# A change to a kernel

A Trainium2 kernel in raw Bass. Each change is traced through the code before it is run; then its result is given, and at the end why.

## The inputs

From the reference program:

~~~python
D_MODEL = 1024
BATCH = 1
SEQ = 128
DEPTH = 2
DEC_BATCH = 1
DEC_SEQ = 512
PAST_LEN = 128
GRID_W = 64
ATTN_WIDTH = 512
N_HEADS = 8
N_KV_HEADS = 2
HEAD_DIM = 64
GQA = N_HEADS // N_KV_HEADS
ROPE_THETA = 10000.0
ROT_PAIRS = HEAD_DIM // 4
Q_BLOCK = 128
SSM_WIDTH = 512
SSM_HEADS = 8
SSM_HEAD_DIM = 64
SSM_GROUPS = 2
SSM_STATE = 64
CONV_W = 5
CHUNK = 128
N_EXPERTS = 16
EC_FACTOR = 2
EXPERT_FF = 1024
EPS = 1e-6
MIX_WIDTH = ATTN_WIDTH + SSM_WIDTH
Q_DIM = N_HEADS * HEAD_DIM
KV_DIM = N_KV_HEADS * HEAD_DIM
BC_DIM = SSM_GROUPS * SSM_STATE
CONV_DIM = SSM_WIDTH + 2 * BC_DIM
IN_DIM = Q_DIM + 2 * KV_DIM + CONV_DIM + SSM_WIDTH + 2 * SSM_HEADS
SPLITS = (Q_DIM, Q_DIM + KV_DIM, Q_DIM + 2 * KV_DIM, Q_DIM + 2 * KV_DIM + CONV_DIM,
          Q_DIM + 2 * KV_DIM + CONV_DIM + SSM_WIDTH)
kernel_name = "hybrid_attn_ssd_ec_diffusion_step"
~~~

The reference program's inputs, by name, type and shape:

~~~text
x_prompt: float32 [1, 128, 1024]
x_sample: float32 [1, 512, 1024]
cache_k: float32 [1, 2, 128, 2, 64]
cache_v: float32 [1, 2, 128, 2, 64]
state_ssm: float32 [1, 2, 2, 8, 64, 64]
c: float32 [1, 1024]
c_ctx: float32 [1024]
norm1: float32 [2, 1024]
norm2: float32 [2, 1024]
ada_w: float32 [2, 1024, 6144]
ada_b: float32 [2, 6144]
w_in: float32 [2, 1024, 2064]
conv_w: float32 [2, 5, 768]
conv_b: float32 [2, 768]
q_norm: float32 [2, 64]
k_norm: float32 [2, 64]
A_log: float32 [2, 2, 8]
dt_bias: float32 [2, 2, 8]
d_skip: float32 [2, 8]
ssm_norm: float32 [2, 512]
w_out: float32 [2, 1024, 1024]
w_router: float32 [2, 1024, 16]
w_gate: float32 [2, 16, 1024, 1024]
w_up: float32 [2, 16, 1024, 1024]
w_down: float32 [2, 16, 1024, 1024]
~~~

## The kernel

This version passes the check below. Parts that the changes do not touch are left out, as marked.

~~~python
from contextlib import ExitStack
import numpy as np
import concourse.bass as bass
from concourse import mybir
F32 = mybir.dt.float32
F32R = mybir.dt.float32r
I32 = mybir.dt.int32
U32 = mybir.dt.uint32
ALU = mybir.AluOpType
ACT = mybir.ActivationFunctionType
AX = mybir.AxisListType
P = 128
D = 1024
KD = D // P
LAYERS = 2
CTX, LAT = 128, 512
TOK = CTX + LAT
NT = TOK // P
HD = 64
HEADS, KVH = 8, 2
GQ = HEADS // KVH
# ... lines 22 to 28 left out
EXP = 16
CAP_L, CAP_C = 64, 16
SLOT = CAP_L + CAP_C
GRP = 32
# ... lines 33 to 35 left out
PAD = 3 * GRP
MAIN = 768
REST = 256
# ... lines 39 to 45 left out
CL = CW + LAT
# ... lines 47 to 50 left out
def build(nc, x_prompt, x_sample, cache_k, cache_v, state, vrows, bparams, rope, ada_first, ada_rest, w_in, w_out,
          w_router, w_exp, x_res, new_k, new_v, new_h):
    ctx = ExitStack()
    with ctx:
# ... lines 55 to 58 left out
        RA = sb("RA", [P, NT * D])
        ident = sb("ident", [P, P])
# ... lines 61 to 94 left out
        idx_g = sb("idx_g", [SLOT, 1], I32)
# ... lines 96 to 106 left out
        RC = tb("RC", [P, NT * D])
# ... lines 108 to 111 left out
        xe = sb("xe", [P, KD, PAD])
        hdT = sb("hdT", [P, KD, PAD])
        ada1 = sb("ada1", [P, KD, 2 * D])
        PS = ctx.enter_context(nc.psum_tensor("PS", [P, 8 * 512], F32))
        def bank(b, n=512):
            return PS[:, b * 512:b * 512 + n]
        x_t = RA[:, :].rearrange("p (t d) -> p t d", t=NT)
# ... lines 119 to 129 left out
        g1b = RE[:, 0:2 * D].rearrange("p (s d) -> p s d", s=2)
        junk = RE[:, 2 * D:3 * D]
        optmp = RF[:, 0:D]
        halves = RA[:, :].rearrange("p (t c) -> p t c", t=NT)
# ... lines 134 to 138 left out
        qtmp = [a.rearrange("p (h d) -> p h d", h=HEADS) for a in (RA[:, 4096:4352], RA[:, 4352:4608], RE[:, 3200:3456], RE[:, 3456:3712])]
# ... lines 140 to 149 left out
        Gm = [halves[:, 2 + i, 0:512].rearrange("p (r g c) -> p r g c", r=2, g=2) for i in range(2)]
        xskip = arena[:, 5120:6144].rearrange("p (r c) -> p r c", r=2)
        ytmp2 = arena[:, W_Q:W_Q + 1024].rearrange("p (r c) -> p r c", r=2)
        xw = [arena[:, 4096 + 1024 * i:5120 + 1024 * i] for i in range(4)]
# ... lines 154 to 160 stand in the diff
        wb = RE[0:HROW + EXP, HALF:2 * HALF]
        topv = RE[0:HROW + EXP, 2 * HALF:2 * HALF + CAP_L]
        mrg = RE[0:EXP, 2 * HALF + CAP_L:2 * HALF + 4 * CAP_L].rearrange("p (i c) -> p i c", i=3)
        lgT = RF[:, 0:TOK]
        xs_early = [arena[:, t * D:(t + 1) * D] for t in range(4)] + [arena[:, W_Q:W_Q + D]]
        oneh = arena[0:SLOT, W_Q + D:W_Q + D + TOK]
        junk0 = arena[:, W_Q + 2 * D:W_Q + 3 * D]
        primes = []
        class Signal:
            def __init__(self, name, per, unit=1, primed=False):
                self.sem = ctx.enter_context(nc.semaphore(name))
                self.per, self.unit = per, unit
                self.one = int(primed)
                if primed:
                    primes.append(self.sem)
            def at(self, l, n):
                return l * (self.per * self.unit) + (n * self.unit + self.one)
        class Chain:
# ... lines 179 to 183 left out
            def link(self, ins):
                self.n += 1
                ins.then_inc(self.sem, 1)
# ... lines 187 to 193 left out
        vec_in = Signal("vec_in", 2, 16)
# ... lines 195 to 208 left out
        vec_ps = Signal("vec_ps", 1)
# ... lines 210 to 311 left out
        idx_rdy = Signal("idx_rdy", EXP + 2)
        idxs_rdy = Signal("idxs_rdy", EXP)
        held = Signal("held", 2 * EXP + 1, primed=True)
# ... lines 315 to 327 stand in the diff
        g2_rdy = Signal("g2_rdy", 1)
        TG_PS, TG_DVE, TG_ACT = (0, 10, 15), (0, 5, 8), (0, 5, 7)
        def unit(u):
# ... lines 331 to 335 left out
        xT_view = PS[:, 3072:4096].rearrange("p (b c) -> p b c", b=2)[:, :, 0:4 * SLOT].rearrange("p b (j s) -> p b j s", s=SLOT)
# ... lines 337 to 341 left out
        def place(n):
# ... lines 343 to 346 left out
        def _(sp):
# ... lines 348 to 370 left out
            for l in range(LAYERS):
# ... lines 372 to 381 left out
                if l:
                    sp.wait_ge(landed.sem, landed.at(l, 0) - 1)
                    sp.dma_start(arena[:, 0:4 * D].rearrange("p (t d) -> p t d", d=D), x_res[0:4 * P, :].rearrange("(t p) d -> p t d", p=P)
# ... lines 385 to 389 left out
                if l:
                    sp.wait_ge(dn_used.sem, dn_used.at(l, 0))
# ... lines 392 to 422 left out
                def down_parts(E):
                    for j in range(2):
                        sp.wait_ge(dn_used.sem, 2 * E + j)
# ... lines 426 to 475 left out
        def _(pe):
            mm = nc.tensor.matmul
            def vectors_turned(l):
                pe.wait_ge(vec_in.sem, vec_in.at(l, 2))
                nc.tensor.transpose(bank(0, VROWS), vr[0:VROWS, :], ident[0:VROWS, 0:VROWS]).then_inc(vec_ps.sem, 1)
            def first_modulation(l, chunks):
                for c in chunks:
                    if c % 2 == 0:
                        pe.wait_ge(ada_in[c // 2].sem, ada_in[c // 2].at(l, 1))
                    for q in range(4):
                        last = mm(PS[32 * q:32 * q + 2, 512:1024], silc[:, c, :], ada1[:, c, q * 512:(q + 1) * 512],
                                  start=(c == 0), stop=(c == KD - 1), skip_group_check=True)
                if c == KD - 1:
                    last.then_inc(ada_used.sem, 1)
            def first_rows(l):
# ... lines 491 to 493 left out
                for i in range(4):
                    last = nc.tensor.transpose(PS[:, 512 + i * P:512 + (i + 1) * P], mrows[:, i * P:(i + 1) * P], ident[:, :])
                last.then_inc(mod_ps.sem, 1)
            def last_rows_spread(l):
                pe.wait_ge(oh_rdy.sem, oh_rdy.at(l - 1, 1))
                for t in range(NT):
                    if t >= 3:
                        pe.wait_ge(x_add.sem, x_add.at(l - 1, t - 2))
                    for h in range(2):
                        o = last_rows(t) + 512 * h
                        last = mm(PS[:, o:o + 512], oneh[:, t * P:(t + 1) * P], ys[:, h * 512:(h + 1) * 512], start=True, stop=True)
# ... lines 505 to 507 left out
            def transpose_groups(l, groups):
                for g in groups:
# ... lines 510 to 512 left out
                    for i in range(4):
                        t, j = (0, 4 * g + i) if g < 2 else (1 + i, g - 2)
                        if i == 0 and g in (0, 2):
                            pe.wait_ge(xn_rdy.sem, xn_rdy.at(l, NT if g else 1))
                        src = xs_early[t] if l else x_t[:, t, :]
                        last = nc.tensor.transpose(bank(group_bank(l, g))[:, i * P:(i + 1) * P], src[:, j * P:(j + 1) * P], ident[:, :])
                    last.then_inc(tg_ps.sem, 1)
# ... lines 520 to 528 stand in the diff
                last.then_inc(xT_ps.sem, 1)
            def gate_up(l, e, E):
                pe.wait_ge(xe_rdy.sem, l * (EXP + 1) + (e + 1))
                for k in range(KD):
# ... lines 533 to 551 stand in the diff
                for k in range(KD):
                    if k % 4 == 0:
                        pe.wait_ge(ew_in[4 + k // 4].sem, E * 16 + 16)
                    w = down_weights(k)
                    flags = dict(stop=(k == KD - 1), skip_group_check=True)
                    first = k == 0
                    tok = lambda grp: hdT[:, k, GRP * grp:GRP * (grp + 1)]
                    for q in range(3):
                        mm(PS[GRP * q:GRP * (q + 1), 1536:2048], tok(q), w[:, 0:512], start=first, **flags)
                    for grp in range(2):
                        mm(PS[96:P, 1536 + grp * REST:1536 + (grp + 1) * REST], tok(grp), w[:, MAIN:D],
                           start=first and grp == 0, **flags)
                    for q in range(3):
                        mm(PS[GRP * q:GRP * (q + 1), 2048:2304], tok(q), w[:, 512:MAIN], start=first, **flags)
                    last = mm(PS[96:P, 2048:2304], tok(2), w[:, MAIN:D], start=first, **flags)
                    if k % 4 == 3:
                        last.then_inc(dn_used.sem, 1)
            pe.wait_ge(dve_consts, 4)
            pe.wait_ge(pool_consts, 5)
            for l in range(LAYERS):
# ... lines 572 to 583 left out
                def project(width, lhs, rhs, midway=None):
# ... lines 585 to 589 left out
                    o = place(n) * 512
                    for k in range(KD):
# ... lines 592 to 596 left out
                        last = mm(PS[:, o:o + width], lhs(k), rhs(k), start=(k == 0), stop=(k == KD - 1))
                    last.then_inc(ip_ps.sem, 1)
                    n += 1
                def rest_of_modulation(c):
                    pe.wait_ge(ada2_in[c % 2].sem, ada2_in[c % 2].at(l, c // 2 + 1))
                    for b in range(2):
                        for q in range(4):
                            last = mm(PS[32 * q:32 * q + 2, (6 + b) * 512:(7 + b) * 512], silc[:, c, :],
                                      ada2[:, c % 2, (4 * b + q) * 512:(4 * b + q + 1) * 512],
                                      start=(c == 0), stop=(c == KD - 1), skip_group_check=True)
                    last.then_inc(ada2_used.sem, 1)
                def conv_tokens(t):
# ... lines 609 to 612 left out
                    for c in range(5):
                        last = nc.tensor.transpose(PS[:, 2048 + c * P:2048 + (c + 1) * P], cv[:, c, conv_cols(t)], ident[:, :])
                    last.then_inc(tok_ps.sem, 1)
                def sums():
                    pe.wait_ge(ip_ev.sem, ip_ev.at(l, 17))
                    pe.wait_ge(a_rdy.sem, a_rdy.at(l, 1))
                    mm(PS[:, 1024:1064], upto[:, :], adt[:, :, 0:8], start=True, stop=True)
                    mm(PS[:, 1064:1104], since[:, :], adt[:, :, 8:16], start=True, stop=True)
                    mm(PS[:, 1104:1144], ones[:, :], adt[:, :, 0:8], start=True, stop=True)
                    mm(PS[:, 1144:1184], ones[:, :], adt[:, :, 8:16], start=True, stop=True).then_inc(cs_ps.sem, 1)
# ... lines 623 to 689 left out
                def within_chunk(t):
                    if t:
                        pe.wait_ge(yd_ev.sem, yd_ev.at(l, t))
                    for r in range(2):
                        pe.wait_ge(w_rdy.sem, w_rdy.at(l, 2 * t + r + 1))
                        pe.wait_ge(xdt_rdy.sem, xdt_rdy.at(l, 2 * t + r + 1))
                        for h in range(8):
                            last = mm(PS[:, 2048 + h * HD:2048 + (h + 1) * HD], EW[t % 2][:, r, h * P:(h + 1) * P],
                                      xdt[t % 2][:, r, h * HD:(h + 1) * HD], start=(r == 0 and h == 0), stop=(r == 1),
                                      skip_group_check=True)
# ... lines 700 to 781 left out
                def qk(u):
# ... lines 783 to 785 left out
                    if u == 0:
                        for m in range(GQ):
                            for g in range(KVH):
                                rows = slice(g * HD, (g + 1) * HD)
                                last = mm(PS[:, 3072 + g * 512 + m * P:3072 + g * 512 + (m + 1) * P], qT[rows, 0, m * P:(m + 1) * P], kT[rows, 0:P],
                                          start=True, stop=True)
                    else:
                        for o, n_, k0 in ((0, LAT, 2 * P), (LAT, P, P)):
                            for g in range(KVH):
                                rows = slice(g * HD, (g + 1) * HD)
# ... lines 796 to 859 left out
                for g in range(5):
# ... lines 861 to 865 left out
                    b = bank((4, 5, 6, 2, 3)[g])
                    for i in range(4):
                        t, j = (1 + i, 3 + g) if g else (0, 4 + i)
                        last = nc.tensor.transpose(b[:, i * P:(i + 1) * P], cat[:, t, j * P:(j + 1) * P], ident[:, :])
# ... lines 870 to 873 left out
                def normed_tile(t):
# ... lines 875 to 878 left out
                    for j in range(KD):
                        o = (4 + 2 * (t % 2)) * 512 + j * P
                        last = nc.tensor.transpose(PS[:, o:o + P], x_t[:, t, j * P:(j + 1) * P], ident[:, :])
                    last.then_inc(tg_ps.sem, 1)
                for t in range(NT):
# ... lines 884 to 888 left out
                    for hlf in range(2):
                        for k in range(KD):
                            o = (t % 2) * 1024 + hlf * 512
                            w = KD * IN_DIM + k * D + hlf * 512
                            last = mm(PS[:, o:o + 512], hT[:, k, t * P:(t + 1) * P], arena[:, w:w + 512],
# ... lines 894 to 898 left out
                def router(o, t0, t1):
                    pe.wait_ge(tg_dve.sem, tg_dve.at(l, TG_DVE[2] + t1))
                    pe.wait_ge(tg_act.sem, tg_act.at(l, TG_ACT[2] + t1))
                    for k in range(0, KD, 4):
                        for q in range(4):
                            last = mm(PS[32 * q:32 * q + EXP, o:o + (t1 - t0) * P], wr[:, k + q, :], hT[:, k + q, t0 * P:t1 * P],
                                      start=(k == 0), stop=(k + 4 == KD), skip_group_check=True)
                    return last
                def logits_turned(o, t0, t1):
                    for t in range(t0, t1):
                        last = nc.tensor.transpose(PS[:, o + (t - t0) * P:o + (t - t0 + 1) * P], lgT[:, t * P:(t + 1) * P], ident[:, :])
# ... lines 910 to 921 left out
                for t in range(NT):
                    last = nc.tensor.transpose(PS[0:EXP, t * P:(t + 1) * P], aff[:, t, :], ident[:, :])
                last.then_inc(affT_ps.sem, 1)
                for s in range(2):
                    for j in range(KD):
                        o = 2048 + (s * KD + j) * P
                        last = nc.tensor.transpose(PS[:, o:o + P], mod[:, 40 + j, s:s + 1].to_broadcast([P, P]), ident[:, :])
                last.then_inc(g2_ps.sem, 1)
                pe.wait_ge(top_rdy.sem, top_rdy.at(l, 1))
                for i in range(2):
                    last = nc.tensor.transpose(PS[0:SLOT, 1024 + i * P:1024 + (i + 1) * P], top[:, i, :], ident[:, :])
# ... lines 933 to 951 stand in the diff
                    first_modulation(l + 1, range(4))
                down(l * EXP + EXP - 1)
                if l + 1 < LAYERS:
# ... lines 955 to 957 left out
        def _(act):
# ... lines 959 to 963 left out
            def move_groups(l, amp, shift):
                for g in range(1, 10, 2):
                    act.wait_ge(tg_ps.sem, tg_ps.at(l, g + 1))
                    b = bank(group_bank(l, g))
# ... lines 968 to 973 left out
            def put(out, in_, a, s):
                if a is None:
                    return A(out, in_, ACT.Copy)
                if s is None:
                    return A(out, in_, ACT.Copy, scale=a)
                return A(out, in_, ACT.Identity, scale=a, bias=s)
            def shifted(l, t):
                act.wait_ge(tg_ps.sem, tg_ps.at(l, TG_PS[2] + t + 1))
                for j in range(4, KD):
                    o = (4 + 2 * (t % 2)) * 512 + j * P
                    last = put(hT[:, j, t * P:(t + 1) * P], PS[:, o:o + P], amp2[:, j, min(t, 1):min(t, 1) + 1],
                               mod[:, 24 + j, min(t, 1):min(t, 1) + 1])
# ... lines 986 to 1004 stand in the diff
                    act.dma_start(x_t[:, 1:NT, :], x_sample.rearrange("(t p) d -> p t d", p=P)).then_inc(x_in.sem, 16)
                act.wait_ge(vp_rdy.sem, vp_rdy.at(l, 1))
                if l == 0:
                    A(silc[:, :, :].rearrange("p k s -> p s k"), vp[:, R_C:R_C + 16].rearrange("p (s k) -> p s k", s=2),
                      ACT.Silu).then_inc(silc_rdy.sem, 1)
                def rows_copied():
                    act.wait_ge(ada_used.sem, ada_used.at(l, 1))
                    act.wait_ge(rows0.sem, rows0.at(l, 1))
                    for q in range(4) if l else (0, 1):
                        last = A(mrows[32 * q:32 * q + 2, :], PS[32 * q:32 * q + 2, 512:1024], ACT.Copy)
# ... lines 1015 to 1031 left out
                def evac(out, in_):
                    nonlocal n
                    act.wait_ge(ip_ps.sem, ip_ps.at(l, n + 1))
                    A(out, in_, ACT.Copy).then_inc(ip_ev.sem, 1)
                    n += 1
                def conv_silu(c):
                    act.wait_ge(conv_rdy.sem, conv_rdy.at(l, c + 1))
                    A(cv[:, c, :], cv[:, c, :], ACT.Silu).then_inc(xs_rdy.sem, 1)
                for c in range(NC_):
                    evac(xin[:, c, CW + 2:CW + 2 + LAT], bank(place(n)))
                    evac(xin[:, c, 2:2 + CTX], bank(place(n), CTX))
# ... lines 1043 to 1047 left out
                def keys_evac(t):
                    nonlocal n
                    b = bank(place(n))
                    act.wait_ge(ip_ps.sem, ip_ps.at(l, n + 1))
                    A(kv_t[:, t, :], b[:, 0:256], ACT.Copy)
                    A(dtr[:, t, :], b[:, 256:272], ACT.Copy).then_inc(ip_ev.sem, 1)
                    n += 1
                def queries_evac(t):
                    evac(q_t[:, t, :].rearrange("p (m g d) -> p g m d", m=GQ, g=KVH),
                         bank(place(n)).rearrange("p (g m d) -> p g m d", g=KVH, m=GQ))
                def tokens_evac(t):
                    act.wait_ge(tok_ps.sem, tok_ps.at(l, t + 1))
                    A(tokx[:, t, :], PS[:, 2048:2688], ACT.Copy).then_inc(tok_ev.sem, 1)
# ... lines 1061 to 1072 left out
                def queries_out(t):
                    act.wait_ge(qT_ps.sem, qT_ps.at(l, t + 1))
                    A(qT[:, t, 0:512], bank((5, 1, 2, 3, 1)[t]), ACT.Copy).then_inc(qT_rdy.sem, 1)
# ... lines 1076 to 1110 left out
                for t in range(NT):
                    if t == 0:
                        act.wait_ge(hf_ps.sem, hf_ps.at(l, 1))
                        act.wait_ge(h0_ps.sem, h0_ps.at(l, 1))
                        A(hst[:, :, :, :].rearrange("p r m c -> p (r m c)"), bank(6), ACT.Copy).then_inc(hf_ev.sem, 1)
# ... lines 1116 to 1122 left out
                    A(z_t[:, t, :], bank(place(n)), ACT.Silu).then_inc(ip_ev.sem, 1)
                    n += 1
                    if t == NT - 2:
                        act.wait_ge(kT_ps.sem, kT_ps.at(l, 1))
                        A(kT, PS[:, 1024:1792], ACT.Copy).then_inc(kT_rdy.sem, 1)
# ... lines 1128 to 1136 left out
                def unnormed(n):
# ... lines 1138 to 1140 left out
                    A(o_sb, bank(7), ACT.Copy).then_inc(o_cp.sem, 1)
# ... lines 1142 to 1165 left out
                A(g1b[:, 0, :], PS[:, 0:1024], ACT.Copy)
                A(g1b[:, 1, :], PS[:, 1024:2048], ACT.Copy).then_inc(g1_rdy.sem, 1)
                unnormed(GQ)
                for g in (1, 3):
                    act.wait_ge(tg_ps.sem, tg_ps.at(l, TG_PS[1] + g + 1))
                    A(hT[:, 3 + g, CTX:TOK], bank((4, 5, 6, 2, 3)[g]), ACT.Copy, scale=vp[:, R_SN + g - 1:R_SN + g]).then_inc(tg_act.sem, 1)
# ... lines 1172 to 1183 left out
                A(lgT[:, 0:3 * P], PS[:, 1024:1024 + 3 * P], ACT.Copy).then_inc(lg_cp.sem, 1)
                shifted(l, NT - 1)
                act.wait_ge(lg_ps.sem, lg_ps.at(l, 2))
                A(lgT[:, 3 * P:TOK], PS[:, 1536:1536 + 2 * P], ACT.Copy).then_inc(lg_cp.sem, 1)
# ... lines 1188 to 1190 left out
                act.wait_ge(stored.sem, stored.at(l, 2 * NT))
                A(g2r[0:CAP_L, :], PS[0:CAP_L, 3072:4096], ACT.Copy)
                for st in range(2):
# ... lines 1194 to 1204 stand in the diff
            chain = Chain(dve, "dve_chain", DVE_LINKS)
            first = Chain(dve, "dve_first", DVE_FIRST)
            loop = Chain(dve, "dve_loop", DVE_LOOP)
            link = chain.link
            def also(sig, ins, l, n):
                ins.then_inc(sig.sem, 1)
# ... lines 1211 to 1219 left out
            def move_groups(l, amp, shift):
                for g in range(0, 10, 2):
                    dve.wait_ge(tg_ps.sem, tg_ps.at(l, g + 1))
                    b = bank(group_bank(l, g))
# ... lines 1224 to 1234 left out
                return V.tensor_scalar(out, in_, a, s, ALU.mult, ALU.add)
            def column(ch, l, e, i, out, sig):
                ins = V.tensor_scalar(out, col[:, i, bass.ds(e, 1)] if not isinstance(e, int) else col[:, i, e:e + 1],
# ... lines 1238 to 1262 stand in the diff
                V.tensor_scalar(gcur[:, :].unsqueeze(2), gall[:, :, e:e + 1] if isinstance(e, int) else gall[:, :, bass.ds(e, 1)],
                                1.0, None, ALU.mult).then_inc(idxs_rdy.sem, 1)
                dve.wait_ge(idxs_rdy.sem, E + 1)
                dve.wait_ge(dn_used.sem, 2 * E + 3)
                V.scalar_tensor_tensor(ys[:, 0:MAIN], PS[0:SLOT, 1536:1536 + MAIN], gcur[0:SLOT, 0:1], g2r[:, 0:MAIN],
                                       ALU.mult, ALU.mult)
                for g, n in enumerate((GRP, GRP, CAP_C)):
                    o = 1536 + g * REST
                    ins = V.scalar_tensor_tensor(ys[GRP * g:GRP * g + n, MAIN:D], PS[PAD:PAD + n, o:o + REST], gcur[PAD:PAD + n, g:g + 1],
                                                 g2x[0:n, g // 2, :], ALU.mult, ALU.mult)
                ins.then_inc(ys_rdy.sem, 1)
            def vectors_in(l):
                dve.wait_ge(vec_ps.sem, vec_ps.at(l, 1))
                also(vp_rdy, V.tensor_copy(vp[:, :], bank(0, VROWS)), l, 1)
                V.memset(mrows, 0.0).then_inc(rows0.sem, 1)
            def last_slots(l):
                dve.wait_ge(iota_ps.sem, iota_ps.at(l, 1))
                for t in range(NT):
                    ins = V.tensor_scalar(oneh[:, t * P:(t + 1) * P], PS[0:SLOT, 1024:1024 + P], float(t * P - 1), col[:, 1, EXP - 1:EXP],
                                          ALU.add, ALU.is_equal)
                ins.then_inc(oh_rdy.sem, 1)
# ... lines 1284 to 1293 left out
            for l in range(LAYERS):
# ... lines 1295 to 1297 left out
                def rows_copied():
                    dve.wait_ge(ada_used.sem, ada_used.at(l, 1))
                    dve.wait_ge(rows0.sem, rows0.at(l, 1))
                    for q in (2, 3):
                        ins = V.tensor_copy(mrows[32 * q:32 * q + 2, :], PS[32 * q:32 * q + 2, 512:1024])
                    ins.then_inc(rows_dve.sem, 1)
                def modulation(b, place):
                    src = place.rearrange("p (i q c) -> p q i c", i=4, q=4)[:, :, :, 0:2]
                    return V.tensor_tensor(mod[:, 16 * b:16 * b + 16, :].rearrange("p (q i) s -> p q i s", q=4), src,
                                           vp[:, 16 * b:16 * b + 16].rearrange("p (q i) -> p q i", q=4).unsqueeze(3).broadcast_to([P, 4, 4, 2]), ALU.add)
                def first_rows():
# ... lines 1309 to 1311 left out
                    link(modulation(0, bank(1)))
# ... lines 1313 to 1318 left out
                def added(t):
                    dve.wait_ge(oh_ps.sem, oh_ps.at(l - 1, t + 1))
                    o = last_rows(t)
                    V.tensor_tensor(xs_early[t], PS[:, o:o + D], xs_early[t], ALU.add).then_inc(x_add.sem, 1)
                if l:
# ... lines 1324 to 1326 left out
                    mean_eps(l, 0, 0, D)
# ... lines 1328 to 1345 left out
                for c in range(NC_):
                    dve.wait_ge(tap0.sem, tap0.at(l, c + 1))
                    for w in range(1, CONV_W):
                        r_ = R_CW + w * NC_ + c
                        ins = V.scalar_tensor_tensor(cv[:, c, :], xin[:, c, w:w + CL], vp[:, r_:r_ + 1], cv[:, c, :], ALU.mult, ALU.add)
                        if w < CONV_W - 1:
                            link(ins)
                    ins.then_inc(conv_rdy.sem, 1)
# ... lines 1354 to 1375 left out
                for q in (2, 3):
                    ins = V.tensor_copy(mrows2[32 * q:32 * q + 2, :, :], PS[32 * q:32 * q + 2, 3072:4096].rearrange("p (b c) -> p b c", b=2))
                ins.then_inc(rows_dve2.sem, 1)
# ... lines 1379 to 1382 left out
                for h in range(KVH):
# ... lines 1384 to 1393 left out
                    ins = V.tensor_tensor(hi, ktmp[2], ktmp[3], ALU.add)
                    if h == KVH - 1:
                        ins.then_inc(k_rdy.sem, 1)
# ... lines 1397 to 1405 left out
                for g in range(2):
                    rows = slice(g * HD, (g + 1) * HD)
# ... lines 1408 to 1434 left out
                def masked(t):
                    dve.wait_ge(G_ps.sem, G_ps.at(l, 2 * t + 2))
                    for r in range(2):
                        G2 = bank(5, 256).rearrange("p (g c) -> p g c", g=2)
                        ins = V.tensor_tensor(Gm[t % 2][:, r, :, :], G2, (upto, since)[r][:, :].unsqueeze(1).broadcast_to([P, 2, P]), ALU.mult)
                    also(gm_rdy, ins, l, t + 1)
                def weights(t):
                    for r in range(2):
                        dve.wait_ge(e_rdy.sem, e_rdy.at(l, 2 * t + r + 1))
                        for g in range(2):
                            e_ = EW[t % 2][:, r, g * 512:(g + 1) * 512].rearrange("p (h i) -> p h i", h=GQ)
                            ins = V.tensor_tensor(e_, e_, Gm[t % 2][:, r, g, :].unsqueeze(1).broadcast_to([P, GQ, P]), ALU.mult)
                        ins.then_inc(w_rdy.sem, 1)
                masked(0)
                weights(0)
                for s in range(4):
                    dve.wait_ge(S_ps.sem, S_ps.at(l, s + 1))
                    if s == 0:
                        V.tensor_copy(hctx.rearrange("p r c -> p (r c)"), bank(4)).then_inc(h_rdy.sem, 1)
# ... lines 1454 to 1459 left out
                def tile_out(t):
                    y = cat[:, t, 512:1024]
                    dve.wait_ge(skip_rdy.sem, skip_rdy.at(l, t + 1))
                    if t:
                        dve.wait_ge(y_ps.sem, y_ps.at(l, t))
                        for r in range(2):
                            off = PS[:, 3072:4096].rearrange("p (g r c) -> p g r c", g=2, r=2)[:, :, r, :].rearrange("p g (h c) -> p g h c", c=HD)
                            ins = V.tensor_tensor(ytmp2[:, r, :].rearrange("p (g h c) -> p g h c", g=2, c=HD), off,
# ... lines 1468 to 1506 left out
                def attended(n):
# ... lines 1508 to 1510 left out
                    V.tensor_tensor(out, shape(bank(7)), shape(o_sb), ALU.mult).then_inc(o_ev.sem, 1)
                def maxima(u):
                    t, m = unit(u)
                    dve.wait_ge(s_ps.sem, s_ps.at(l, u + 1))
                    for g in range(KVH):
                        if u == 0:
                            ins = V.tensor_reduce(nmax[:, 0, :, g:g + 1], bank(6 + g).rearrange("p (m s) -> p m s", m=GQ),
                                                  AX.X, ALU.max, negate=True)
                        else:
                            ins = V.tensor_reduce(nmax[:, t, m, g:g + 1], PS[:, g * 1024:g * 1024 + LAT + P], AX.X, ALU.max, negate=True)
                        ins.then_inc(max_rdy.sem, 1)
# ... lines 1522 to 1539 left out
                for g in (0, 2, 4):
                    dve.wait_ge(tg_ps.sem, tg_ps.at(l, TG_PS[1] + g + 1))
                    b = bank((4, 5, 6, 2, 3)[g])
                    if g:
                        ins = V.tensor_scalar(hT[:, 3 + g, CTX:TOK], b, vp[:, R_SN + g - 1:R_SN + g], None, ALU.mult)
                    else:
                        for i in range(4):
                            ins = V.tensor_scalar(hT[:, 4 + i, 0:CTX], b[:, i * P:(i + 1) * P], vp[:, R_SN + i:R_SN + i + 1], None, ALU.mult)
                    ins.then_inc(tg_dve.sem, 1)
# ... lines 1549 to 1551 left out
                def shifted(t):
                    dve.wait_ge(tg_ps.sem, tg_ps.at(l, TG_PS[2] + t + 1))
                    st = min(t, 1)
                    for j in range(4):
                        o = (4 + 2 * (t % 2)) * 512 + j * P
                        ins = V.tensor_scalar(hT[:, j, t * P:(t + 1) * P], PS[:, o:o + P], amp2[:, j, st:st + 1], mod[:, 24 + j, st:st + 1],
                                              ALU.mult, ALU.add)
                    ins.then_inc(tg_dve.sem, 1)
# ... lines 1560 to 1563 left out
                for t in range(NT - 1):
                    dve.wait_ge(op_ps.sem, op_ps.at(l, t + 1))
                    also(x2_rdy, gated(t, slice(0, D), op_ev, t + 1), l, t + 1)
                    if t:
                        shifted(t - 1)
                    mean_eps(l, 2, t, D)
# ... lines 1570 to 1578 left out
                mean_eps(l, 2, NT - 1, D)
# ... lines 1580 to 1583 left out
                for i, (o, t0, t1) in enumerate(((3072, 0, 3), (3584, 3, 5))):
                    dve.wait_ge(lgt_ps.sem, lgt_ps.at(l, i + 1))
                    lg = PS[:, o:o + (t1 - t0) * P].rearrange("p (t q c) -> p t q c", t=t1 - t0, q=4)[:, :, :, 0:EXP].rearrange("p t q e -> p t e q")
                    ins = V.tensor_reduce(aff[:, t0:t1, :], lg, AX.X, ALU.add)
                link(ins)
# ... lines 1589 to 1601 left out
                for i in range(CAP_L // 8):
# ... lines 1603 to 1605 left out
                    if i + 1 < CAP_L // 8:
                        ins = V.match_replace(nxt, topv[:, o], cur, -1.0)
                        V.max_index(topu[:, o], topv[:, o], cur)
                        link(ins)
# ... lines 1610 to 1628 left out
                V.memset(xe[:, :, SLOT:PAD], 0.0)
                V.tensor_copy(gall[0:SLOT, 0, :], PS[0:SLOT, 1024:1024 + EXP])
                for g, n in enumerate((GRP, GRP, CAP_C)):
                    V.tensor_copy(gall[PAD:PAD + n, g, :], PS[GRP * g:GRP * g + n, 1024:1024 + EXP])
                also(col_rdy, V.tensor_copy(col[:, :, 0:EXP], PS[0:SLOT, 1024:1280].rearrange("p (i e) -> p i e", i=2)[:, :, 0:EXP]), l, 1)
# ... lines 1634 to 1651 stand in the diff
                    vectors_in(l + 1)
                    last_slots(l)
                rows_out(l, EXP - 1, l * EXP + EXP - 1)
        @block.gpsimd
        def _(pool):
# ... lines 1657 to 1662 left out
            G.memset(ident[:, :], 0.0).then_inc(pool_consts, 1)
            pool.wait_ge(pool_consts, 2)
            pool.wait_ge(dve_consts, 4)
            G.affine_select(out=ident[:, :], in_=ident[:, :], compare_op=ALU.not_equal, fill=1.0, base=0,
# ... lines 1667 to 1675 left out
            def gather():
                G.indirect_dma_start(out=xg, out_offset=None, in_=xn_dram[:, :],
                                     in_offset=bass.IndirectOffsetOnAxis(ap=idx_g[:, 0:1], axis=0),
                                     ).then_inc(gathered.sem, 16)
            def scatter(E, before):
                pool.wait_ge(ys_rdy.sem, E + 2)
                hold_here(before)
                G.indirect_dma_start(out=x_res[:, :], out_offset=bass.IndirectOffsetOnAxis(ap=idx_s[:, 0:1], axis=0),
# ... lines 1684 to 1688 left out
            for l in range(LAYERS):
# ... lines 1690 to 1742 left out
                pool.wait_ge(stored.sem, stored.at(l, 2 * NT))
                pool.wait_ge(tg_ps.sem, tg_ps.at(l, 20))
                pool.wait_ge(idx_rdy.sem, idx_rdy.at(l, 1))
# ... lines 1746 to 1752 stand in the diff
                next_gather(1, held.at(l, 1))
                next_gather(2, held.at(l, 2))
                with pool.Fori(1, EXP - 1) as e:
                    E = l * EXP + e
# ... lines 1757 to 1764 left out
                pool.wait_ge(gathered.sem, gathered.at(l, EXP + 1))
            land(LAYERS * EXP - 1)
DVE_LINKS, DVE_FIRST, DVE_LOOP = 101, 2, 1
def rope_table():
    t = np.arange(LAT)
    inv = (10000.0 ** (-np.arange(16, dtype=np.float32) / np.float32(16))).astype(np.float32)
    ang = np.concatenate([(t // GRID_W).astype(np.float32)[:, None] * inv,
                          (t % GRID_W).astype(np.float32)[:, None] * inv], axis=1)
    tab = np.zeros((TOK, 64), np.float32)
    tab[:, 0:32] = 1.0
    tab[CTX:, 0:32] = np.cos(ang)
    tab[CTX:, 32:64] = np.sin(ang)
    return np.ascontiguousarray(tab.reshape(NT, P, 64).transpose(1, 0, 2))
def by_pairs(w_out):
    heads = w_out[:, 0:HEADS * HD].reshape(LAYERS, KVH, GQ, HD, D).transpose(0, 2, 1, 3, 4).reshape(LAYERS, HEADS * HD, D)
    return np.concatenate([heads, w_out[:, HEADS * HD:]], axis=1)
def input_groups(w_in):
    by_rows = lambda w: w.reshape(LAYERS, KD, P, -1).transpose(0, 2, 1, 3).reshape(LAYERS, P, -1)
    chunks = [by_rows(w_in[..., 768 + c * P:768 + (c + 1) * P]) for c in range(NC_)]
    steps = np.concatenate([w_in[..., 512:768], w_in[..., 2048:2064]], axis=-1)
    return np.concatenate([by_rows(w_in[..., 1536:2048]), *chunks, by_rows(steps), by_rows(w_in[..., 0:512])], axis=-1)
def expert_slabs(w_gate, w_up, w_down):
# ... lines 1787 to 1794 stand in the diff
    from concourse.bass_utils import run_bass_kernel_spmd
    a = {k: np.asarray(v) for k, v in inputs.items()}
    L = LAYERS
    both = lambda v: np.broadcast_to(v.reshape(1, 8, P), (L, 8, P))
    arrays = {
        "x_prompt": a["x_prompt"].reshape(CTX, D),
        "x_sample": a["x_sample"].reshape(LAT, D),
        "cache_k": a["cache_k"].reshape(L, P, P),
        "cache_v": a["cache_v"].reshape(L, P, P),
        "state": a["state_ssm"].reshape(L, 2, HEADS, HD, HD),
        "vrows": np.concatenate([
            a["ada_b"].reshape(L, 48, P), a["norm1"].reshape(L, 8, P), a["norm2"].reshape(L, 8, P),
            a["ssm_norm"].reshape(L, 4, P), a["conv_b"].reshape(L, NC_, P),
            a["conv_w"].reshape(L, CONV_W * NC_, P), both(a["c_ctx"]), both(a["c"])], axis=1),
        "bparams": np.concatenate([
            a["q_norm"], a["k_norm"], a["A_log"].reshape(L, 16), a["dt_bias"].reshape(L, 16), a["d_skip"]], axis=1),
        "rope": rope_table(),
        "ada_first": a["ada_w"][..., 0:2 * D], "ada_rest": a["ada_w"][..., 2 * D:], "w_in": input_groups(a["w_in"]), "w_out": by_pairs(a["w_out"]), "w_router": a["w_router"],
        "w_exp": expert_slabs(a["w_gate"], a["w_up"], a["w_down"]),
    }
    arrays = {k: np.ascontiguousarray(v) for k, v in arrays.items()}
    outs = {"x_res": (TOK, D), "new_k": (L, P, P), "new_v": (L, P, P), "new_h": (L, 2, HEADS, HD, HD)}
# ... lines 1817 to 1821 left out
    x = np.asarray(r["x_res"])
    return (x[0:CTX].reshape(1, CTX, D), x[CTX:TOK].reshape(1, LAT, D),
            np.asarray(r["new_k"]).reshape(1, L, CTX, KVH, HD), np.asarray(r["new_v"]).reshape(1, L, CTX, KVH, HD),
            np.asarray(r["new_h"]).reshape(1, L, 2, HEADS, HD, HD))
~~~

## The check

Each version is built for the chip and then run in the instruction-level simulator with its race detector on. The run must end, and the outputs must be finite and agree with the reference within bounds. A version can fail by a data race, a semaphore race, a deadlock, NaN or inf, wrong values, a read of memory that it has not written, or a refusal by the build. The simulator fills memory that was never written with NaN and refuses most reads of bytes that still belong to an earlier tile.

## Change 1, to the kernel above

~~~diff
--- before.py
+++ after.py
@@ -154,7 +154,9 @@
         sqtmp = RF[:, 2048:2560]
         xg = RA[0:SLOT, 0:D]
         ys = RA[0:SLOT, D:2 * D]
-        hid = RA[:, 2 * D:2 * D + MAIN]
+        hid = RA[:, 2 * D:2 * D + MAIN].rearrange("p (g c) -> p g c", g=3)
+        xq = RA[:, 4 * D:4 * D + KD * PAD].rearrange("p (j s) -> p j s", j=KD)
+        xg_rows = RA[0:PAD, 0:D].rearrange("p (j c) -> p j c", j=KD)
         g2r = RA[0:SLOT, 3 * D:4 * D]
         g2x = RA[96:P, 3 * D:3 * D + 2 * REST].rearrange("p (s c) -> p s c", s=2)
         wa = RE[0:HROW + EXP, 0:HALF]
@@ -315,13 +317,13 @@
         gathered = Signal("gathered", EXP + 1, 16)
         scattered = Signal("scattered", EXP, 16)
         landed = Signal("landed", EXP, primed=True)
-        xT_ps = Signal("xT_ps", EXP + 1)
+        xT_ps = Signal("xT_ps", 1)
+        xq_rdy = Signal("xq_rdy", EXP)
         xe_rdy = Signal("xe_rdy", EXP + 1)
         gu_used = Signal("gu_used", 4 * EXP)
         dn_used = Signal("dn_used", 2 * EXP, primed=True)
-        sg_rdy = Signal("sg_rdy", 3 * EXP)
-        hm_rdy = Signal("hm_rdy", 3 * EXP)
-        ht_ps = Signal("ht_ps", EXP)
+        sg_rdy = Signal("sg_rdy", EXP)
+        hm_rdy = Signal("hm_rdy", EXP)
         hd_rdy = Signal("hd_rdy", EXP)
         ys_rdy = Signal("ys_rdy", EXP, primed=True)
         g2_ps = Signal("g2_ps", 1)
@@ -520,9 +522,8 @@
             def transposed(l, use):
                 pe.wait_ge(tg_dve.sem, tg_dve.at(l, (TG_DVE[1:] + (13,))[use]))
                 pe.wait_ge(tg_act.sem, tg_act.at(l, (TG_ACT[1:] + (12,))[use]))
-            def tokens_in(l, e):
-                n = l * (EXP + 1) + e
-                pe.wait_ge(gathered.sem, n * 16 + 16)
+            def first_tokens(l):
+                pe.wait_ge(gathered.sem, l * (EXP + 1) * 16 + 16)
                 for k in range(8):
                     o = (6 + k // 4) * 512 + (k % 4) * SLOT
                     last = nc.tensor.transpose(PS[:, o:o + SLOT], xg[:, k * P:(k + 1) * P], ident[0:SLOT, 0:SLOT])
@@ -533,19 +534,12 @@
                     if k % 2 == 0:
                         pe.wait_ge(ew_in[k // 2].sem, E * 16 + 16)
                     w = gate_up_weights(k)
-                    for c in range(3):
+                    for g in range(3):
                         for q in range(4):
-                            grp, col_ = (q, c) if q < 3 else (c, 3)
-                            last = mm(PS[GRP * q:GRP * (q + 1), c * 512:(c + 1) * 512], xe[:, k, GRP * grp:GRP * (grp + 1)],
-                                      w[:, col_, :], start=(k == 0), stop=(k == KD - 1), skip_group_check=True)
+                            last = mm(PS[GRP * q:GRP * (q + 1), g * 512:(g + 1) * 512], xe[:, k, GRP * g:GRP * (g + 1)],
+                                      w[:, q, :], start=(k == 0), stop=(k == KD - 1), skip_group_check=True)
                     if k % 2:
                         last.then_inc(gu_used.sem, 1)
-            def hidden(E):
-                pe.wait_ge(hm_rdy.sem, 3 * E + 3)
-                for j in range(6):
-                    o = 2560 + j * P if j < 4 else (6 + j - 4) * 512 + 384
-                    last = nc.tensor.transpose(PS[:, o:o + P], hid[:, j * P:(j + 1) * P], ident[:, :])
-                last.then_inc(ht_ps.sem, 1)
             def down(E):
                 pe.wait_ge(ys_rdy.sem, E + 1)
                 pe.wait_ge(hd_rdy.sem, E + 1)
@@ -933,19 +927,14 @@
                 last.then_inc(col_ps.sem, 1)
                 pe.wait_ge(col_rdy.sem, col_rdy.at(l, 1))
                 pe.wait_ge(g2_rdy.sem, g2_rdy.at(l, 1))
-                tokens_in(l, 0)
+                first_tokens(l)
                 gate_up(l, 0, l * EXP)
-                tokens_in(l, 1)
-                pe.wait_ge(xe_rdy.sem, xe_rdy.at(l, 2))
-                hidden(l * EXP)
                 with pe.Fori(1, EXP) as e:
                     E = l * EXP + e
+                    pe.wait_ge(hm_rdy.sem, E)
                     gate_up(l, e, E)
-                    pe.wait_ge(hd_rdy.sem, E)
-                    tokens_in(l, e + 1)
                     down(E - 1)
-                    pe.wait_ge(xe_rdy.sem, l * (EXP + 1) + (e + 2))
-                    hidden(E)
+                pe.wait_ge(hm_rdy.sem, hm_rdy.at(l, EXP))
                 if l + 1 < LAYERS:
                     vectors_turned(l + 1)
                     mm(PS[:, 1024:1024 + P], ones[:, :], upto[:, :], start=True, stop=True).then_inc(iota_ps.sem, 1)
@@ -986,19 +975,9 @@
                 last.then_inc(tg_act.sem, 1)
             def silu_gate(E):
                 act.wait_ge(gu_used.sem, 4 * E + 4)
-                A(hid[0:PAD, 0:512], PS[0:PAD, 0:512], ACT.Silu).then_inc(sg_rdy.sem, 1)
-                A(hid[0:PAD, 512:MAIN], PS[0:PAD, 1024:1024 + REST], ACT.Silu).then_inc(sg_rdy.sem, 1)
-                A(hid[PAD:P, :].rearrange("p (g c) -> p g c", g=3),
-                  PS[PAD:P, 0:1536].rearrange("p (g c) -> p g c", g=3)[:, :, 0:REST], ACT.Silu).then_inc(sg_rdy.sem, 1)
-            def hidden_in(E):
-                act.wait_ge(ht_ps.sem, E + 1)
-                low = bank(5).rearrange("p (j s) -> p j s", j=4)
-                high = PS[:, 3072:4096].rearrange("p (j s) -> p j s", j=2)[:, :, 384:512]
-                A(hdT[:, 0:4, :], low[:, :, 0:PAD], ACT.Copy)
-                A(hdT[:, 4:6, :], high[:, :, 0:PAD], ACT.Copy)
-                for g in range(2):
-                    A(hdT[:, 6:8, GRP * g:GRP * (g + 1)], low[:, 2 * g:2 * g + 2, PAD:P], ACT.Copy)
-                A(hdT[:, 6:8, 2 * GRP:PAD], high[:, :, PAD:P], ACT.Copy).then_inc(hd_rdy.sem, 1)
+                if not isinstance(E, int) or E:
+                    act.wait_ge(hd_rdy.sem, E)
+                A(hid, PS[:, 0:1536].rearrange("p (g c) -> p g c", g=3)[:, :, 0:REST], ACT.Silu).then_inc(sg_rdy.sem, 1)
             for l in range(LAYERS):
                 if l == 0:
                     act.dma_start(x_t[:, 0, :], x_prompt).then_inc(x_in.sem, 16)
@@ -1194,11 +1173,8 @@
                     A(g2x[:, st, :], PS[PAD:P, 3072 - 1024 * st + MAIN:3072 - 1024 * st + D], ACT.Copy)
                 A(g2r[CAP_L:SLOT, :], PS[CAP_L:SLOT, 2048:3072], ACT.Copy).then_inc(g2_rdy.sem, 1)
                 silu_gate(l * EXP)
-                hidden_in(l * EXP)
                 with act.Fori(1, EXP) as e:
-                    E = l * EXP + e
-                    silu_gate(E)
-                    hidden_in(E)
+                    silu_gate(l * EXP + e)
         @block.vector
         def _(dve):
             V = nc.vector
@@ -1238,25 +1214,38 @@
                                       1.0, None, ALU.mult)
                 if sig:
                     ins.then_inc(sig.sem, 1)
-            def tokens_in(ch, l, e):
-                n = l * (EXP + 1) + e
-                dve.wait_ge(xT_ps.sem, n + 1)
+            def first_tokens(ch, l):
+                dve.wait_ge(xT_ps.sem, xT_ps.at(l, 1))
+                scaled(ch, xT_view)
+            def scaled(ch, place):
                 for i, (m, op) in enumerate(((amp2[:, :, :], ALU.mult), (mod[:, 24:32, :], ALU.add))):
                     for st, a, w in ((1, 0, CAP_L), (0, CAP_L, CAP_C)):
                         v = m[:, :, st:st + 1].rearrange("p (b j) s -> p b j s", b=2).broadcast_to([P, 2, 4, w])
-                        rows = xT_view[:, :, :, a:a + w]
+                        rows = place[:, :, :, a:a + w]
                         out = xe[:, :, a:a + w].rearrange("p (b j) s -> p b j s", b=2) if i else rows
                         ins = V.tensor_tensor(out, rows, v, op)
                     if i == 0:
                         ch.link(ins)
                 ins.then_inc(xe_rdy.sem, 1)
+            def tokens_turned(l, e):
+                dve.wait_ge(gathered.sem, (l * (EXP + 1) + e) * 16 + 16)
+                dve.wait_ge(xe_rdy.sem, l * (EXP + 1) + e)
+                for g in range(3):
+                    for q in range(4):
+                        ins = V.transpose(xq[GRP * q:GRP * (q + 1), :, GRP * g:GRP * (g + 1)],
+                                          xg_rows[GRP * g:GRP * (g + 1), :, GRP * q:GRP * (q + 1)])
+                ins.then_inc(xq_rdy.sem, 1)
+            def tokens_in(ch, l, e):
+                dve.wait_ge(xq_rdy.sem, l * EXP + e)
+                scaled(ch, xq.rearrange("p (b j) s -> p b j s", b=2))
             def times_up(E):
-                rest = PS[PAD:P, 0:1536].rearrange("p (g c) -> p g c", g=3)[:, :, REST:512]
-                hrest = hid[PAD:P, :].rearrange("p (g c) -> p g c", g=3)
-                for i, (h_, up) in enumerate(((hid[0:PAD, 0:512], PS[0:PAD, 512:1024]),
-                                              (hid[0:PAD, 512:MAIN], PS[0:PAD, 1024 + REST:1536]), (hrest, rest))):
-                    dve.wait_ge(sg_rdy.sem, 3 * E + (i + 1))
-                    V.tensor_tensor(h_, h_, up, ALU.mult).then_inc(hm_rdy.sem, 1)
+                dve.wait_ge(sg_rdy.sem, E + 1)
+                V.tensor_tensor(hid, hid, PS[:, 0:1536].rearrange("p (g c) -> p g c", g=3)[:, :, REST:512], ALU.mult).then_inc(hm_rdy.sem, 1)
+            def hidden_turned(E):
+                dve.wait_ge(hm_rdy.sem, E + 1)
+                dve.wait_ge(dn_used.sem, 2 * E + 1)
+                V.transpose(hdT[:, :, :].rearrange("p b (g s) -> p g b s", g=3),
+                            hid.rearrange("p g (b r) -> p g b r", r=GRP)).then_inc(hd_rdy.sem, 1)
             def rows_out(l, e, E):
                 dve.wait_ge(landed.sem, E + 1)
                 column(None, l, e, 1, idx_s[:, :], None)
@@ -1634,18 +1623,22 @@
                 chain.end()
                 first.start(l)
                 column(first, l, 0, 1, idx_g[:, :], idx_rdy)
-                tokens_in(first, l, 0)
+                first_tokens(first, l)
                 column(first, l, 1, 1, idx_g[:, :], idx_rdy)
+                tokens_turned(l, 1)
+                column(first, l, 2, 1, idx_g[:, :], idx_rdy)
                 times_up(l * EXP)
                 tokens_in(first, l, 1)
-                column(first, l, 2, 1, idx_g[:, :], idx_rdy)
+                hidden_turned(l * EXP)
                 first.end()
                 with dve.Fori(1, EXP) as e:
                     E = l * EXP + e
                     loop.start(l * (EXP - 1) + e - 1)
+                    tokens_turned(l, e + 1)
+                    column(loop, l, e + 2, 1, idx_g[:, :], idx_rdy)
                     times_up(E)
                     tokens_in(loop, l, e + 1)
-                    column(loop, l, e + 2, 1, idx_g[:, :], idx_rdy)
+                    hidden_turned(E)
                     rows_out(l, e - 1, E - 1)
                     loop.end()
                 if l + 1 < LAYERS:
@@ -1746,7 +1739,10 @@
                 hold_here(held.at(l, 0))
                 gather()
                 def next_gather(e, before):
-                    pool.wait_ge(xT_ps.sem, l * (EXP + 1) + e)
+                    if isinstance(e, int) and e == 1:
+                        pool.wait_ge(xT_ps.sem, xT_ps.at(l, 1))
+                    else:
+                        pool.wait_ge(xq_rdy.sem, l * EXP + e - 1)
                     pool.wait_ge(idx_rdy.sem, idx_rdy.at(l, 1) + e)
                     hold_here(before)
                     gather()
@@ -1787,8 +1783,8 @@
     n = LAYERS * EXP
     g = w_gate.reshape(n, 4, 2, P, FF).transpose(0, 1, 3, 2, 4)
     u = w_up.reshape(n, 4, 2, P, FF).transpose(0, 1, 3, 2, 4)
-    d = w_down.reshape(n, 2, 4, P, D).transpose(0, 1, 3, 2, 4).reshape(n, 2, P, 4096)
-    gu = np.concatenate([g[..., 0:512], u[..., 0:512], g[..., 512:MAIN], u[..., 512:MAIN], g[..., MAIN:], u[..., MAIN:]], axis=-1)
+    d = w_down.reshape(n, 4, KD, GRP, D).transpose(0, 2, 1, 3, 4).reshape(n, 2, 4, P, D).transpose(0, 1, 3, 2, 4).reshape(n, 2, P, 4096)
+    gu = np.concatenate([w[..., q * REST:(q + 1) * REST] for q in range(4) for w in (g, u)], axis=-1)
     return np.concatenate([gu.reshape(n, 4, P, 4096), d], axis=1).reshape(n, 6 * P, 4096)
 def kernel(**inputs):
     import concourse.bacc as bacc
~~~

### Trace

1. The hunks, in order:
- Views: `hid` becomes [128,3,256] over RA 2048:2816. New `xq` is [128,8,96] over RA 4096:4864, and `xg_rows` is [96,8,128] over RA 0:1024.
- Signals: `xT_ps` drops to 1 per layer, `xq_rdy` is new at 16, `sg_rdy` and `hm_rdy` go to 16, `ht_ps` is gone.
- PE: `first_tokens` transposes only expert 0. `gate_up` uses bank g for slot group g and quadrant q for column chunk q. `hidden` is gone.
- PE main: waits on `hm_rdy` replace the transposes.
- ACT: one SiLU per expert, and `hidden_in` is gone.
- ACT main: the `hidden_in` calls go.
- DVE: `scaled`, `tokens_turned` and `hidden_turned` are new; `times_up` is one instruction.
- DVE main: new order of calls.
- Pool: `next_gather` waits on `xT_ps` for e=1, otherwise on `xq_rdy`.
- Host: `w_down` and gate/up columns are permuted.

2. Space and overlap in RA (5120 columns): xg is 0:1024, ys 1024:2048, hid 2048:2816, g2r/g2x 3072:4096, xq 4096:4864. They are disjoint. xq covers the old x_t tile 4. Could that tile still be read when DVE writes xq? `tokens_turned` waits for a gather, and Pool issues gathers only after `stored.at(l, 2 * NT)` and `tg_ps.at(l, 20)`, so the stores and PE transposes of tile 4 are done.

3. Does `xg_rows` read unwritten rows? The gather fills rows 0..79; group 2 reads rows 64..95. Rows 80..95 hold x_t tile 0, first written on all 128 partitions by `act.dma_start(x_t[:, 0, :], x_prompt)`, and x_t is in place again in each layer where `normed_tile` transposes it. The values are finite and land in xq columns 80..95. `scaled` takes only 0:64 and 64:80, and xe 80:96 stays at the memset zero. Closed.

4. Token transpose values. VectorE transposes 32x32 blocks, as the Trainium skill's VectorE page states. For (g,q), the input is rows 32g.., all j, columns 32q.. of [32,8,32]; the output is partitions 32q.., all j, columns 32g... Per j, xq[32q+c, j, 32g+s] = xg[32g+s, 128j+32q+c], which is the matrix PE used to produce. The loop covers 3x4 quadrant pairs, hence all 128 partitions and 96 columns. There is one tensor input, so the two-input quadrant hazard does not arise. In `scaled`, xq and amp2/mod are both SBUF inputs but start at partition 0.

5. Gate and up layout. Host: for q in 0..3, gate 256q.. then up 256q.., giving 8x256=2048 per k, the same [4,512] shape per k. PE puts group g in bank g, quadrant q, from `w[:, q, :]`. Each bank x quadrant receives one chain of 8 with start at k=0, so no zero region is cleared by another group. Increments at k=1,3,5,7 give 4 on `gu_used`, matching `4 * E + 4`.

6. Hidden transpose. hid[32q+s, g, c] is slot 32g+s, feature 256q+c. The transpose reads [128, g, b, r] and writes hdT viewed [128, g, b, s]; both are (3,8,32), so hdT[32q+r, b, 32g+s] is feature 256q+32b+r. Host `w_down` is reshaped (n,4,8,32,D), transposed to (n,b,q,r,D), then regrouped so chunk k=b has row 32q+r. The same feature stands on both sides. The view has partition plus three free dims, as `scaled` already uses. RA and hdT come from the same `sb` call form with no explicit dtype. Whether the builder's `transpose` accepts four-byte elements and multi-dim views is stated by no printed line; the skill names only 32x32 blocks with both dims divisible by 32, which holds.

7. `times_up`: inputs are hid in SBUF and PSUM banks 0..2, columns 256:512. One PSUM input is legal. It waits `sg_rdy >= E+1`, one increment per SiLU.

8. Counts around hid and banks 0..2. gate_up(E) starts after `hm_rdy >= E`, so times_up(E-1), and the SiLU before it, has finished. SiLU(E) waits `hd_rdy >= E`, so hidden_turned(E-1) has read hid. E=0 skips it; E=16 in layer 1 is a nonzero int and waits for 16. Loop values are not ints and wait. Layer end: PE waits `hm_rdy.at(l,16)` before `vectors_turned` writes bank 0 and the iota matmul writes bank 2. Closed.

9. hdT reuse: hidden_turned(E) waits `dn_used >= 2E+1`. Primed 1 plus two per down means downs 0..E-1 are finished. E=0 needs 1, the prime. The last, E=31, needs 63, which is down(30). down(E) waits `hd_rdy >= E+1`. Good.

10. xe and xq reuse. tokens_in(e+1) follows times_up(E), hence `gu_used` for expert E is full and xe is free. tokens_turned(e+1) waits `xe_rdy >= 17l+e+1`: first_tokens plus tokens_in 1..e, so xq has been read. tokens_in(e) waits `xq_rdy >= 16l+e`; turns 1..16 give 16 per layer. The in-place multiply is linked before the add; links are 2 in `first` and 1 per loop trip, matching `DVE_FIRST, DVE_LOOP` = 2, 1.

11. Gathers. Gather 1 waits `xT_ps` l+1, so PE has read xg. Gather e>=2 waits `xq_rdy >= 16l+e-1`, so tokens_turned(e-1) has read xg. This also keeps one gather in flight, so `gathered >= (17l+e)*16+16` cannot be filled early by another DMA, the hazard the Trainium skill's DMA page describes. idx_g: column 1 follows first_tokens (gather 0 done); column 2 follows tokens_turned(1); column e+2 follows tokens_turned(e+1). Each overwrite follows completion of the gather that used it. `idx_rdy` gets 3+15=18=EXP+2.

12. Could the engines cycle? First trips: gather 0, first_tokens, gate_up(0), SiLU(0); meanwhile column 1, gather 1, turn 1, column 2, gather 2, times_up(0), tokens_in(1), hidden_turned(0). Trip e=1: turn 2, column 3, gate_up(1), SiLU with hd_rdy 1 met, times_up(1), tokens_in(2); down(0) needs hd_rdy 1 and the ys prime; hidden_turned(1) needs dn_used 3 from down(0); rows_out(0) needs dn_used 3 and landed 1. Trip 8 has the same shape. Trip 15: turn 16 needs gather 16; column 17; down(14); rows_out(14). Afterwards PE does vectors, iota, modulation, down(15), and DVE follows in that order.
The lines of the Pool loop body are left out. A gather e+2 placed in Pool trip e needs turn e+1 and column e+2, both at the head of DVE trip e, before rows_out(E-1). Neither order of that gather and scatter(E-1) closes a cycle.

13. Next-layer overwrites of xq, xg and hid: the last DVE readers precede `vectors_in`, whose `vp_rdy` ACT waits on before layer 1. Their last counts (`xq_rdy`, `hd_rdy`) are also waited on by DVE and PE. Banks 6 and 7: first_tokens' in-place work ends at the xe_rdy that gate_up(0) awaits.

14. Weighing: no count, address or feature order fails. The riskiest access is the DVE read of xg against the next gather, closed by `pool.wait_ge(xq_rdy.sem, l * EXP + e - 1)`. What remains is the builder's acceptance of the multi-dim fp32 block transpose. The forecast is a pass.

Verdict before the run: it passes the check (chance of passing: 81 in 100).

### Result

The version passed the check. It also gave the right result on a Trainium2 chip.

## Why change 1 passed

A near version failed with a data race:

~~~text
PsumBankConflict: PSUM bank conflict (core 0): PE WRITE(PS) and the earlier DVE READ(PS) both use PSUM bank 0, partitions 0-31, and nothing orders them: the earlier instruction is DVE instruction #842 and engine PE is only synchronized with DVE instructions through #828.
Prior Instruction I-5882 : DVE TensorTensor wait:S[sg_rdy]>=R[DVE_tmp_5854] out=[dt.float32@RA_set+2048:[[5120, 128], [1, 768]]] in=[dt.float32@RA_set+2048:[[5120, 128], [1, 768]], dt.float32@PS_set+256:[[4096, 128], [512, 3], [1, 256]]] op=AluOpType.mult  update:S[hm_rdy]++1
[cut]
~~~

From that version to this one:

~~~diff
--- before.py
+++ after.py
@@ -935,4 +935,5 @@
                     gate_up(l, e, E)
                     down(E - 1)
+                pe.wait_ge(hm_rdy.sem, hm_rdy.at(l, EXP))
                 if l + 1 < LAYERS:
                     vectors_turned(l + 1)
~~~

The weakest place is the end of a layer's expert loop. Inside the loop each `gate_up(l, e, E)` is preceded by `pe.wait_ge(hm_rdy.sem, E)`, so PE overwrites banks 0 to 2 only after `times_up(E - 1)` has read them. After the last trip nothing in the loop covers `times_up` of expert 15. The last `down` waits on `hd_rdy`, which would imply it, but it comes after `vectors_turned(l + 1)`, which transposes into `bank(0, VROWS)`, and after the iota matmul into `PS[:, 1024:1024 + P]`, which is bank 2.

`pe.wait_ge(hm_rdy.sem, hm_rdy.at(l, EXP))` closes this: it needs 16 increments per layer, the last from `times_up` of expert 15.

The near version lacks only that line. Its message shows a DVE TensorTensor reading PS from column 256 in three steps of 512, updating `hm_rdy`, against a PE write in bank 0, partitions 0-31. The read is `times_up`; the write is likely the transpose in `vectors_turned`, as the PE instruction is not named. The rule is in the PSUM page and the message: two engines on one bank and quadrant must be ordered. Before the change, `hidden(E)` waited `hm_rdy` to `3 * E + 3` at the end of each trip and gave that order.

The trace in hindsight. The forecast was right. Step 8 decided it: it names the wait after the loop and both writes, to bank 0 and bank 2.

Step 13 holds when its two counts are read in order: a layer's last `xq_rdy` is waited on by DVE in `tokens_in`, and its last `hd_rdy` by PE in the final `down`.

Step 6 left open whether the builder takes the four-byte, multi-dimensional block transpose; the pass and the chip run settle that. Step 12 rested on the left-out Pool loop lines; the pass settles that no deadlock follows in the simulator.

To carry over. When a change removes a block whose wait also protected PSUM banks, check the first writes to those banks after the loop's last trip, not only those inside the loop.
